# A change to a kernel

A Trainium2 kernel in raw Bass. Each change is traced through the code before it is run; then its result is given, and at the end why.

## The inputs

From the reference program:

~~~python
D_MODEL = 1024
BATCH = 1
SEQ = 512
DEPTH = 1
NSA_HEADS = 8
NSA_KV_GROUPS = 2
NSA_HEAD_DIM = 64
CMP_LEN = 32
CMP_STRIDE = 16
CMP_HIDDEN = 256
SEL_BLOCK = 64
SEL_TOPK = 16
WINDOW = 512
MLA_HEADS = 8
MLA_NOPE = 64
MLA_ROPE = 32
MLA_V = 64
MLA_Q_RANK = 384
MLA_KV_RANK = 256
ROPE_THETA = 10000.0
D_FF = 4 * D_MODEL
Q_BLOCK = 128
EPS = 1e-6
FORCE_BONUS = 1000.0
NSA_HG = NSA_HEADS // NSA_KV_GROUPS
NSA_Q_DIM = NSA_HEADS * NSA_HEAD_DIM
NSA_KV_DIM = NSA_KV_GROUPS * NSA_HEAD_DIM
IN_SPLITS = (NSA_Q_DIM, NSA_KV_DIM, NSA_KV_DIM, NSA_KV_DIM, NSA_KV_DIM, NSA_KV_DIM, NSA_KV_DIM,
             3 * NSA_HEADS, MLA_Q_RANK, MLA_KV_RANK, MLA_ROPE, D_MODEL, D_MODEL)
IN_DIM = sum(IN_SPLITS)
CHUNK = 64
HEAD_SIZE = 64
D_RWKV = D_MODEL
N_RWKV_HEADS = D_RWKV // HEAD_SIZE
D_CONV = D_MODEL
CONV_WIDTH = 31
D_DECAY_LORA = 64
D_AAA_LORA = 64
D_GATE_LORA = 128
D_FF_2 = 4 * D_MODEL
N_BRANCHES = 2
RMS_EPS = 1e-6
LN_EPS = 1e-5
GN_EPS = 64e-5
DECAY_OFFSET = 0.5
def setup_inputs(seed=0):
    out = dict(first_inputs(seed))
    for name, value in second_inputs(seed + 1).items():
        if name != "x":
            out[name + "_2"] = value
    return out
def setup_inputs(seed=0):
    import zlib
    import numpy as np
    out = dict(_drawn_inputs(seed))
    spreads = {}
    factors = {'b_ada': 2.791,
     'g_mix': 4.188,
     'pe_ck': 8.0,
     'pe_cv': 5.324,
     'g_cq': 8.0,
     'g_ckv': 7.805,
     'b_gate_2': 3.369,
     'aaa_a0_2': 3.689,
     'k_k_2': 28.258,
     'ln_x_g_2': 3.965,
     'ln_x_b_2': 8.0,
     'conv_b_2': 4.483,
     'conv_ln_g_2': 3.225,
     'conv_ln_b_2': 8.0,
     'norm_ff_g_2': 3.212}
    for name, (base, spread) in spreads.items():
        noise = np.random.default_rng([zlib.crc32(name.encode()), seed]).standard_normal(out[name].shape)
        drawn = base * np.exp(spread * noise) if base else spread * noise
        out[name] = __import__('jax').numpy.asarray(drawn.astype(out[name].dtype))
    for name, factor in factors.items():
        out[name] = (out[name] * factor).astype(out[name].dtype)
    return out
~~~

## The kernel

This version passes the check below. Parts that the changes do not touch are left out, as marked.

~~~python
from contextlib import ExitStack
import numpy as np
import concourse.bass as bass
from concourse import mybir
F32 = mybir.dt.float32
F32R = mybir.dt.float32r
ACT = mybir.ActivationFunctionType
ALU = mybir.AluOpType
P = 128
S = 512
D = 1024
KT = D // P
TT = S // P
DFF = 4 * D
NCH = DFF // D
H, G, DH = 8, 2, 64
HG = H // G
CL, CS, CHID = 32, 16, 256
NC = S // CS - CL // CS + 1
LP = CL * DH // P
MH, NOPE, ROPE, MV = 8, 64, 32, 64
DQK = NOPE + ROPE
QR, KVR = 384, 256
EPS = 1e-6
BIG = 1e30
RH, RN = 16, 64
CH = 64
NCK = S // CH
LEVELS = 5
CONV = 31
# ... lines 31 to 33 left out
NBANK = 7
OBANK = 7
NRAW, NHL = 4, 2
def vec_columns():
# ... lines 38 to 42 left out
    at, n = {}, 0
    for name, w in names:
        at[name] = n
# ... lines 46 to 59 stand in the diff
    out += [("split", f[1]) for f in rwkv_order() if f[0] == "part" and f[2] == 0]
    out += [("split", (n, m)) for n in ("pr", "pc") for m in range(KT)]
# ... lines 62 to 72 left out
def tile_ahead(j):
    k, r, v, g = (parts(what, 4) for what in (("rkv", j, 1), ("rkv", j, 0), ("rkv", j, 2), ("glu", j, 1)))
    return (k + [("lw2", j)] + r[:2] + [("mix", j, 1), ("scan", j)] + r[2:] + [("la2", j)] + v[:2] + [("mix", j, 0), ("kk", j)]
            + v[2:3] + [("lg2", j)] + v[3:] + [("kkss", j)] + g[:1] + [("mix", j, 2)] + g[1:2] + [("kkb", j)] + g[2:3] + [("bonus", j)]
            + g[3:] + [("at", j)])
def first_tile():
# ... lines 79 to 86 stand in the diff
        ahead = tile_ahead(j + 1) if j + 1 < KT else []
        last = parts(("glu", j + 1, 0), KT) if j + 1 < KT else []
# ... lines 89 to 114 left out
    gates = [f for m in range(16) for f in parts(("gate2", m), 1)]
# ... lines 116 to 120 left out
BLOCKS = weight_blocks()
BLOCK_AT = {what: b for b, (_, what) in enumerate(BLOCKS)}
SPLIT_AT = {}
for _b, (_kind, _what) in enumerate(BLOCKS):
    if _kind == "split":
        SPLIT_AT[_what] = len(SPLIT_AT)
# ... lines 127 to 130 left out
def attention_order(units):
    for i in range(len(units) + LAG_O):
        if i < len(units):
            yield "S", i
        if 0 <= i - LAG_T < len(units):
            yield "PT", i - LAG_T
# ... lines 137 to 154 stand in the diff
    for f in rwkv_order():
        if f[0] == "part" and f[3] == KT:
            out.append(f[1])
        elif f[0] in IN_BANKS:
# ... lines 159 to 165 left out
def bank_places():
    bank, turn, used, at = {}, {}, [0] * NBANK, [0, 0, 0]
# ... lines 168 to 171 left out
        elif name[0] in ("rkv", "glu", "gate2", "lora"):
# ... lines 173 to 177 left out
        bank[name], turn[name] = b, used[b]
# ... lines 179 to 191 left out
def split_order():
# ... lines 193 to 196 left out
    out += [("y2", m) for m in range(KT)] + [("ff2", k) for k in range(KT)]
    return out + [("hid", 2, c, m) for c in range(NCH) for m in range(KT)]
# ... lines 199 to 204 stand in the diff
    off = np.arange(S)[None, :] - (S - P)
    dist = (i - off).astype(f)
# ... lines 207 to 232 left out
CONSTS = {"rw": (2 + LEVELS + 1 + 1) * P, "eye_ones": 2 * P, "alibi": H * S, "cmpb": TT * H * NC, "causal": S, "rope": S}
def build_program(nc, io):
    x_in, vec_in, w_in, out = io["x"], io["vec"], io["w"], io["out"]
    ctx = ExitStack()
    with ctx:
        def sb(name, shape, dt=F32, at=ctx):
            return at.enter_context(nc.sbuf_tensor(name, shape, dt))
        def sem(name):
            return ctx.enter_context(nc.semaphore(name))
        x = sb("x", [P, KT, S])
        vec = sb("vec", [P, NVEC])
        eye_ones = sb("eye_ones", [P, 2 * P])
        eye, ones = eye_ones[:, 0:P], eye_ones[:, P:2 * P]
        raw = sb("raw", [P, NRAW, D])
        whi = sb("whi", [P, NHL, D], F32R)
        wlo = sb("wlo", [P, NHL, D], F32R)
        ah = sb("ah", [P, 2, KT, S], F32R)
        tmp = sb("tmp", [P, NTMP, S])
        sq = sb("sq", [P, 2, S])
        rstd = sb("rstd", [P, S])
        mod = sb("mod", [P, 48])
        modg = sb("modg", [P, 2 * KT])
# ... lines 255 to 258 left out
            cqh = sb("cqh", [P, 2, 5, S], F32R, at)
            zkr = sb("zkr", [P, S], F32, at)
# ... lines 261 to 263 left out
                qT = sb("qT", [P, H // 2, S], F32, nsa)
                ksd = sb("ksd", [P, G, S], F32, nsa)
                kwd = sb("kwd", [P, G, S], F32, nsa)
                vtok = sb("vtok", [P, 2, TT, P], F32, nsa)
                kcT = sb("kcT", [P, G * NC], F32, nsa)
                vc = sb("vc", [P, G * DH], F32, nsa)
                gates = sb("gates", [P, TT, 32], F32, nsa)
                alibi = sb("alibi", [P, H, S], F32, nsa)
                cmpb = sb("cmpb", [P, TT, H, NC], F32, nsa)
                sm = sb("sm", [P, 3, S], F32, nsa)
                pt = sb("pt", [P, 2, S], F32, nsa)
# ... lines 275 to 288 left out
        with ExitStack() as at:
            kcd = sb("kcd", [P, 2, G, S], F32, at)
            bkv = sb("bkv", [P, 2, LP, G * NC], F32, at)
            hid = sb("hid", [P, 2, 2, G * NC], F32, at)
            vT = sb("vT", [P, 2, S], F32, at)
            zd = sb("zd", [P, 5, S], F32, at)
        with ExitStack() as at:
            taken = [0]
            def work(name, cols):
                taken[0] += cols
                return sb(name, [P, cols], F32, at)
# ... lines 300 to 302 left out
            rkvp = work("rkvp", 2 * (S + 1))[:, :].rearrange("p (i s) -> p i s", i=2)
            rkv = work("rkv", 3 * S)[:, :].rearrange("p (i s) -> p i s", i=3)
# ... lines 305 to 311 stand in the diff
            ew, ewp = ewall[:, :, 1:], ewall[:, :, 0:CH]
            ewi = work("ewi", S)
            sw, cw, rate, kk = (work(n, S) for n in ("sw", "cw", "rate", "kk"))
            nrt, gnt = work("nrt", 2 * TT), work("gnt", 2 * TT)
            bv = work("bv", 2 * S)[:, :].rearrange("p (i s) -> p i s", i=2)
            gate = work("gate", 2 * S)[:, :].rearrange("p (i s) -> p i s", i=2)
# ... lines 318 to 325 left out
            btok, ktok, vtk = (work(n, S)[:, :].rearrange("p (t n) -> p t n", t=TT) for n in ("btok", "ktok", "vtk"))
            rp = work("rp", S)
# ... lines 328 to 333 stand in the diff
        level = [rw[:, (2 + lv) * P:(3 + lv) * P] for lv in range(LEVELS + 1)]
        heads = rw[:, (3 + LEVELS) * P:(4 + LEVELS) * P]
# ... lines 336 to 343 left out
        with ExitStack() as at:
            hidden = [sb(f"hidden{i}", [P, 2, KT, S], F32R, at) for i in range(2)]
        x_loaded, vec_loaded = sem("x_loaded"), sem("vec_loaded")
        const_loaded = {n: sem(f"{n}_loaded") for n in CONSTS}
        w_loaded = [sem(f"w_loaded{i}") for i in range(NRAW)]
        raw_used = sem("raw_used")
        hi_done, lo_done = sem("hi_done"), sem("lo_done")
        filled = sem("filled")
        emptied = [sem(f"emptied{i}") for i in range(NBANK)]
        dve_step, act_step = sem("dve_step"), sem("act_step")
# ... lines 354 to 359 stand in the diff
        o_hi, o_empty = sem("o_hi"), sem("o_empty")
        nope_done, rope_done, krot_done = sem("nope_done"), sem("rope_done"), sem("krot_done")
        xn_ready = sem("xn_ready")
        zeros_done = sem("zeros_done")
        lora_scaled, lh_ready = sem("lora_scaled"), sem("lh_ready")
        lw_loaded = [sem(f"lw_loaded{i}") for i in range(2)]
        pool_f = sem("pool_f")
        mu_ready = sem("mu_ready")
        cw_ready, exp_ready = sem("cw_ready"), sem("exp_ready")
        kk0_ready, kksq_ready, nrm_ready = sem("kk0_ready"), sem("kksq_ready"), sem("nrm_ready")
        kmod_ready, rk_ready, at_ready = sem("kmod_ready"), sem("rk_ready"), sem("at_ready")
# ... lines 371 to 375 left out
        conv_done, cen_ready, convn_ready = sem("conv_done"), sem("cen_ready"), sem("convn_ready")
# ... lines 377 to 379 left out
        def bank(name):
            return psum[:, BANK[name], :]
        def wait_filled(eng, name):
            eng.wait_ge(filled, FILL[name] + 1)
        def wait_emptied(eng, name):
            eng.wait_ge(emptied[BANK[name]], TURN[name] + 1)
        def emptied_by(ins, name):
            ins.then_inc(emptied[BANK[name]], 1)
        def vcol(name, k=0, n=1):
            return vec[:, VEC[name] + k:VEC[name] + k + n]
        def wait_loaded(eng, what):
            b = BLOCK_AT[what]
            eng.wait_ge(w_loaded[b % NRAW], 16 * (b // NRAW + 1))
        def raw_of(what):
# ... lines 394 to 399 stand in the diff
        @block.sync
        def _(sp):
            sp.dma_start(vec[:, :], vec_in).then_inc(vec_loaded, 16)
            sp.dma_start(x[:, :, :], x_in.rearrange("p (k s) -> p k s", k=KT)).then_inc(x_loaded, 16)
            sp.dma_start(eye_ones[:, :], io["eye_ones"]).then_inc(const_loaded["eye_ones"], 16)
            raws = 0
            for b, (kind, what) in enumerate(BLOCKS):
                if b >= NRAW:
# ... lines 408 to 420 stand in the diff
            sp.wait_ge(xn_ready, 2 * KT)
            sp.dma_start(out.rearrange("p (k s) -> p k s", k=KT), x[:, :, :]).then_inc(stored, 16)
            sp.wait_ge(stored, 16)
        @block.gpsimd
        def _(pool):
            low = [0]
            def weights_ahead(n):
                while low[0] <= min(n, len(SPLITS) - 1):
                    s = low[0]
                    pool.wait_ge(hi_done, s + 1)
                    pool.tensor_tensor(wlo[:, s % NHL, :], raw_of(SPLITS[s]), whi[:, s % NHL, :].bitcast(F32),
                                       ALU.subtract).then_inc(lo_done, 1)
                    low[0] += 1
# ... lines 434 to 489 left out
        def _(pe):
            fills = [0]
            def begin(name):
                assert FILL[name] == fills[0], (name, BANK_ORDER[fills[0]])
                fills[0] += 1
                free(name)
# ... lines 496 to 508 left out
            def product(name, what, a, kts, col0=0, event=None):
                s = SPLIT_AT[what]
                pe.wait_ge(lo_done, s + 1)
                begin(name)
                for i, k in enumerate(kts):
                    if event is not None:
# ... lines 515 to 527 stand in the diff
                begin(("ss", name))
                for k in range(tiles):
                    n = SQ_AT[name, k]
                    pe.wait_ge(sq_ready, n + 1)
                    mm = pe.matmul(bank(("ss", name)), ones, sq[:, n % 2, :], start=k == 0, stop=k == tiles - 1)
                    mm.then_inc(sq_used if k < tiles - 1 else filled, 1)
            def attention(tag, units, at):
                base = {"nsa": 0, "mla": len(NSA_UNITS)}[tag]
                for kind, u in attention_order(units):
# ... lines 537 to 542 left out
                    elif kind == "PT":
# ... lines 544 to 548 left out
                        mm.then_inc(filled, 1)
                    else:
# ... lines 551 to 556 left out
                        for kt, (v, n) in enumerate(vals):
                            mm = pe.matmul(psum[rows, OBANK, qt * P:qt * P + P], v, turned[0:n, u % 2, kt * P:kt * P + P],
# ... lines 559 to 585 stand in the diff
                for q in range(LP // 4):
                    wait_loaded(pe, ("ck", kv, q))
                    w = raw_of(("ck", kv, q))
                    for ht in range(2):
                        for i in range(4):
                            lp = 4 * q + i
                            mm = pe.matmul(bank(("ck", kv, ht))[:, 0:G * NC], w[:, i * CHID + ht * P:i * CHID + ht * P + P],
                                           bkv[:, kv, lp, :], start=lp == 0, stop=lp == LP - 1)
                        if q == LP // 4 - 1:
# ... lines 595 to 614 stand in the diff
                if br == 0:
# ... lines 616 to 643 left out
            pe.wait_ge(rope_done, MH)
            pe.wait_ge(krot_done, 1)
            for i in range(MH // 2):
                wait_emptied(pe, ("uk", i))
            for t in range(TT):
                wait_emptied(pe, ("uv", t))
# ... lines 650 to 659 stand in the diff
            def mlp(n, first):
# ... lines 661 to 669 left out
            for f in rwkv_order():
                kind, j = f[0], f[1]
                if kind == "part":
# ... lines 673 to 681 left out
                    if k1 == KT:
                        assert FILL[what] == fills[0], (what, BANK_ORDER[fills[0]])
                        fills[0] += 1
                        mm.then_inc(filled, 1)
# ... lines 686 to 689 left out
                elif kind not in ("opv", "opa", "ost"):
                    continue
                if kind in ("lw2", "la2", "lg2"):
                    pe.wait_ge(lw_loaded[j % 2], 16 * (j // 2 + 1))
                    pe.wait_ge(lh_ready, 3)
                    rows, cols, i = {"lw2": (slice(0, LORA), slice(0, P), 0), "la2": (slice(LORA, P), slice(0, P), 0),
                                     "lg2": (slice(0, P), slice(P, 2 * P), 1)}[kind]
                    mm = pe.matmul(b, lwt[rows, j % 2, cols], lh[rows, i, :], start=True, stop=True)
                elif kind == "kkss":
# ... lines 699 to 701 left out
                elif kind in ("kkb", "gnb"):
                    src = nrt if kind == "kkb" else gnt
                    pe.wait_ge(nrm_ready if kind == "kkb" else gnr_ready, j + 1)
# ... lines 705 to 844 left out
        def _(act):
            split = [0]
            def weights_ahead(n):
                while split[0] <= min(n, len(SPLITS) - 1):
                    s = split[0]
                    if SPLITS[s][0] == "lora":
                        act.wait_ge(lora_scaled, 1 + 2 * SPLITS[s][1] + (1 - SPLITS[s][2]))
                    else:
                        wait_loaded(act, SPLITS[s])
                    if s >= NHL:
                        act.wait_ge(filled, BLOCK_LAST[SPLITS[s - NHL]] + 1)
                    act.activation(whi[:, s % NHL, :], raw_of(SPLITS[s]), ACT.Copy).then_inc(hi_done, 1)
                    split[0] += 1
            def squares(name, src, wait):
                for k in range(dict(NORMS)[name]):
                    n = SQ_AT[name, k]
                    wait(k)
                    if n >= 2:
                        for nm, tiles in NORMS:
                            if n - 2 == SQ_AT[nm, tiles - 1]:
                                wait_filled(act, ("ss", nm))
                        used = sum(1 for e, (q, kk) in enumerate(SQ_AT) if e <= n - 2 and kk < dict(NORMS)[q] - 1)
                        act.wait_ge(sq_used, used)
                    act.activation(sq[:, n % 2, :], src[:, k, :], ACT.Square).then_inc(sq_ready, 1)
            def root(name):
                wait_emptied(act, ("ss", name))
                act.activation(rstd[:, :], rstd[:, :], ACT.Sqrt).then_inc(root_done, 1)
            def high(event, dst, bias=0.0):
                n = EVENT[event]
                act.wait_ge(pre_split, n + 1)
                act.activation(dst, tmp[:, n % NTMP, :], ACT.Identity, bias=bias).then_inc(hi_ready, 1)
            def empty(name, dst, src=None, **kw):
                wait_filled(act, name)
                emptied_by(act.activation(dst, bank(name) if src is None else src, kw.pop("func", ACT.Copy), **kw), name)
# ... lines 879 to 881 left out
            weights_ahead(NHL - 1)
# ... lines 883 to 932 stand in the diff
                per_pair = 2 * TT * (3 if tag == "nsa" else 1)
                for kind, u in attention_order(units):
                    if kind == "S":
# ... lines 936 to 938 left out
                        act.activation(probs[:, u % 3, 0:w], probs[:, u % 3, 0:w], ACT.Exp, bias=st[:, u % 3, 0:1],
                                       scale=-1.0, accum_out=st[:, u % 3, 1:2]).then_inc(exp_done, 1)
# ... lines 941 to 975 left out
            for m in range(KT):
# ... lines 977 to 982 stand in the diff
                high(("mlp", k), ah[:, 0, k, :], bias=mod[:, 24 + k:25 + k])
# ... lines 984 to 1009 left out
            for f in rwkv_order():
# ... lines 1011 to 1095 left out
                elif kind == "ost":
# ... lines 1097 to 1101 left out
                    act.activation(og, psum[:, OBANK, :], ACT.Copy).then_inc(og_ready, 1)
                elif kind == "gnm":
                    wait_emptied(act, f)
                    act.activation(sq[:, 1, :], og, ACT.Square).then_inc(gnsq_ready, 1)
                elif kind == "gnv":
                    wait_emptied(act, f)
                    act.activation(gnt[:, :], gnt[:, :], ACT.Sqrt).then_inc(gnroot_done, 1)
# ... lines 1109 to 1115 stand in the diff
            act.wait_ge(ao_back, 16)
            for k in range(KT):
# ... lines 1118 to 1132 stand in the diff
            for m in range(KT):
                weights_ahead(SPLIT_AT["pc", m] + 1)
# ... lines 1135 to 1139 left out
            squares("ff2", x, lambda k: wait_emptied(act, ("wo2", k)))
# ... lines 1141 to 1147 left out
        def _(dve):
# ... lines 1149 to 1153 left out
            def mean_square(name, n, eps=EPS):
                wait_filled(dve, ("ss", name))
                emptied_by(dve.tensor_scalar(rstd[:, :], bank(("ss", name)), 1.0 / n, eps, ALU.mult, ALU.add), ("ss", name))
            def inverse_root(name):
                dve.wait_ge(root_done, [n for n, _ in NORMS].index(name) + 1)
                step(dve.reciprocal(rstd[:, :], rstd[:, :]))
# ... lines 1160 to 1168 left out
                return tmp[:, n % NTMP, :]
# ... lines 1170 to 1212 stand in the diff
                def normalize(u):
                    h, qt, br = units[u]
# ... lines 1215 to 1220 left out
                    pr = probs[:, u % 3, 0:w]
                    if gate is None:
                        ins = dve.tensor_scalar(pr, pr, inv, None, ALU.mult)
                    else:
                        ins = dve.tensor_scalar(pr, pr, inv, gate(h, qt, br), ALU.mult, ALU.mult)
# ... lines 1226 to 1233 left out
                        emptied_by(dve.tensor_tensor_reduce(probs[:, u % 3, 0:w], bank(("S", tag, u))[:, 0:w], bias(h, qt, br),
                                                            1.0, 1e25, ALU.add, ALU.min, st[:, u % 3, 0:1]), ("S", tag, u))
# ... lines 1236 to 1254 left out
            dve.tensor_copy(kcat[64:96, 1:MH, :], kcat[64:96, 0:1, :].to_broadcast([32, MH - 1, S])).then_inc(krot_done, 1)
            for h in range(MH):
                wait_filled(dve, ("uq", h))
# ... lines 1258 to 1262 left out
                emptied_by(dve.scalar_tensor_tensor(rtmp[64:96, :], q[96:128, :], -DQK ** -0.5, rope[96:128, :], ALU.mult,
                                                    ALU.mult), ("uq", h))
# ... lines 1265 to 1271 stand in the diff
                    emptied_by(dve.tensor_tensor(sg[:, m, :], bank(("on", m)), sg[:, m, :], ALU.mult), ("on", m))
                    wait_filled(dve, ("om", m))
                    emptied_by(dve.tensor_tensor(sg[:, 8 + m, :], bank(("om", m)), sg[:, 8 + m, :], ALU.mult), ("om", m))
                    wait_emptied(dve, ("on", m))
                    wait_emptied(dve, ("om", m))
                    dve.tensor_tensor(slot(("y", m)), sg[:, m, :], sg[:, 8 + m, :], ALU.add).then_inc(pre_split, 1)
# ... lines 1278 to 1292 left out
                            dve.tensor_tensor(slot(("hid", n, c, m)), sq[:, e % 2, :], sq[:, e % 2, :], ALU.mult).then_inc(pre_split, 1)
# ... lines 1294 to 1315 left out
            def convolve(n):
                j, done = taps
                for w in range(done, min(done + n, CONV)):
                    src, tap, acc = upad[:, w:w + S], vcol("conv_w_2", 8 * w + j), x[:, j, :]
                    if w == 0:
                        ins = dve.tensor_scalar(acc, src, tap, vcol("conv_b_2", j), ALU.mult, ALU.add)
                    else:
                        ins = dve.scalar_tensor_tensor(acc, src, tap, acc, ALU.mult, ALU.add)
                    if w < CONV - 1:
                        step(ins)
                    else:
                        ins.then_inc(conv_done, 1)
                    taps[1] += 1
# ... lines 1329 to 1331 left out
            for f in rwkv_order():
# ... lines 1333 to 1486 left out
                elif kind == "gnend":
                    wait_filled(dve, ("gnb", j))
                    emptied_by(dve.scalar_tensor_tensor(og, og, vcol("ln_x_g_2", j), bank(("gnb", j)), ALU.mult, ALU.mult), ("gnb", j))
                    wait_emptied(dve, ("gnb", j))
                    step(dve.scalar_tensor_tensor(og, og, vcol("ln_x_b_2", j), bv[:, j % 2, :], ALU.add, ALU.add))
# ... lines 1492 to 1501 stand in the diff
                    dve.wait_ge(conv_done, KT)
                ins = dve.scalar_tensor_tensor(x[:, k, :], bank(("convmean",)), -1.0 / D, x[:, k, :], ALU.mult, ALU.add)
                if k < KT - 1:
                    ins.then_inc(cen_ready, 1)
# ... lines 1506 to 1539 left out
def tiles_of(w):
    k, n = w.shape
    return w.reshape(k // P, P, n).transpose(1, 0, 2).reshape(P, -1)
# ... lines 1543 to 1545 left out
    return a if a.shape[1] == n else np.concatenate([a, np.zeros((P, n - a.shape[1]), a.dtype)], 1)
def block_of(what, w):
# ... lines 1548 to 1554 stand in the diff
            return tiles_of(w_in[:, m * P:m * P + P])
# ... lines 1556 to 1560 left out
    if kind == "ck":
        src = w["w_ck1"] if what[1] == 0 else w["w_cv1"]
# ... lines 1563 to 1583 left out
    if kind in ("rkv", "glu"):
# ... lines 1585 to 1588 left out
    if kind in ("pr", "pc", "wo2"):
        src = w[{"pr": "w_rwkv_proj_2", "pc": "w_conv_proj_2", "wo2": "w_out_2"}[kind]]
        return tiles_of(src[:, what[1] * P:what[1] * P + P])
    _, n, c, m = what
# ... lines 1593 to 1609 left out
        elif name in ("mu_lora_2", "conv_w_2", "r_k_2"):
# ... lines 1611 to 1629 left out
~~~

## The check

Each version is built for the chip and then run in the instruction-level simulator with its race detector on. The run must end, and the outputs must be finite and agree with the reference within bounds. A version can fail by a data race, a semaphore race, a deadlock, NaN or inf, wrong values, a read of memory that it has not written, or a refusal by the build. The simulator fills memory that was never written with NaN and refuses most reads of bytes that still belong to an earlier tile.

## Change 1, to the kernel above

~~~diff
--- before.py
+++ after.py
@@ -46,14 +46,23 @@
         n += w
     return at, n
 VEC, NVEC = vec_columns()
+FRONT = [("z", 4), ("z", 5), ("z", 11), ("z", 12), ("ck", 0), ("z", 13), ("ck", 1), ("z", 14), ("ss", "cq"), ("kc",), ("z", 15), ("vc",),
+         ("z", 10), ("norm", "cq"), ("ss", "ckv"), ("z", 7), ("gt",), ("ada", 2), ("z", 9), ("norm", "ckv"), ("vt", 0), ("z", 6), ("vt", 1)]
+FRONT += [("z", m) for m in (8, 0, 1, 2, 3)] + [("ada", 3)]
+Z_ORDER = [f for f in FRONT if f[0] == "z"]
+def ada_beside(f):
+    n = Z_ORDER.index(f)
+    return "ada", 2 + n // KT, n % KT
 def weight_blocks():
-    out = [("raw", ("ada", n)) for n in range(16)]
+    out = [("raw", ("ada", s, k)) for s in range(2) for k in range(KT)]
+    for f in FRONT:
+        if f[0] == "z":
+            out += [("split", f), ("raw", ada_beside(f))]
+        elif f[0] == "ck":
+            out += [("raw", ("ck", f[1], q)) for q in range(LP // 4)]
+    out += [("split", ("uq", i)) for i in range(MH // 2)] + [("split", ("uk",)), ("split", ("uv",))]
     for m in range(16):
-        out.append(("split", ("z", m)))
-        out += [("raw", ("ada", 16 + 2 * m)), ("raw", ("ada", 17 + 2 * m))]
-    out += [("raw", ("ck", kv, q)) for kv in range(2) for q in range(LP // 4)]
-    out += [("split", ("uq", i)) for i in range(MH // 2)] + [("split", ("uk",)), ("split", ("uv",))]
-    out += [("split", ("gate", m)) for m in range(16)]
+        out += [("split", ("gate", m)), ("raw", ("ada", 4 + m // KT, m % KT))]
     out += [("split", ("nm", m)) for m in range(KT)]
     out += [("split", ("wo", m)) for m in range(KT)]
     out += mlp_blocks(1)
@@ -79,8 +88,8 @@
     k, r, v, g1, g0 = (parts(what, 1) for what in (("rkv", 0, 1), ("rkv", 0, 0), ("rkv", 0, 2), ("glu", 0, 1), ("glu", 0, 0)))
     last0, own0, last1, own1 = (parts(("lora", i, half), 1) for i in range(2) for half in (1, 0))
     return (k + [("scale", 0, 1)] + r + [("mix", 0, 1), ("scale", 0, 0)] + last0 + [("mix", 0, 0), ("scale", 1, 1)] + own0
-            + [("scale", 1, 0)] + last1 + [("hidden", 0)] + own1 + [("hidden", 1)] + v + [("mix", 0, 2)] + g1 + [("lw2", 0), ("la2", 0), ("scan", 0)]
-            + [("kk", 0), ("lg2", 0)] + g0 + [("kkss", 0), ("kkb", 0), ("bonus", 0), ("at", 0), ("re", 0)])
+            + [("scale", 1, 0), ("hidden", 0)] + last1 + [("lw2", 0), ("la2", 0)] + own1 + [("scan", 0), ("hidden", 1), ("kk", 0)]
+            + v + [("lg2", 0), ("kkss", 0), ("mix", 0, 2)] + g1 + [("kkb", 0)] + g0 + [("bonus", 0), ("at", 0), ("re", 0)])
 def rwkv_order():
     out = first_tile()
     for j in range(KT):
@@ -137,18 +146,18 @@
         if i >= LAG_O:
             yield "O", i - LAG_O
 def bank_order():
-    out = [("ada", n) for n in range(16)] + [("ss", "mix")]
-    for m in range(16):
-        out += [("z", m), ("ada", 16 + 2 * m), ("ada", 17 + 2 * m)]
-    out += [("vt", 0), ("vt", 1), ("gt",)]
-    out += [("ck", kv, ht) for kv in range(2) for ht in range(2)] + [("kc",), ("vc",)]
-    out += [("ss", "cq"), ("ss", "ckv")]
+    out = [("ss", "mix"), ("ada", 0), ("ada", 1)]
+    for f in FRONT:
+        if f[0] == "ck":
+            out += [("ck", f[1], ht) for ht in range(2)]
+        elif f[0] != "norm":
+            out.append(f)
     out += [(k, "nsa", u) for k, u in attention_order(NSA_UNITS) if k != "O"]
     out += [("uq", h) for h in range(MH)] + [("uk", i) for i in range(MH // 2)] + [("uv", t) for t in range(TT)]
     out += [(k, "mla", u) for k, u in attention_order(MLA_UNITS) if k != "O"]
-    out += [("gate", m) for m in range(16)]
+    out += [("gate", m) for m in range(11)] + [("ada", 4)] + [("gate", m) for m in range(11, 16)]
     for m in range(KT):
-        out += [("on", m), ("om", m)]
+        out += [("on", m), ("om", m)] + ([("ada", 5)] if m == 0 else [])
     out += [("wo", m) for m in range(KT)]
     out += [("ss", "mlp")] + [(f"fc{half}", 1, c, m) for half, c in mlp_order() for m in range(KT)]
     out += [("ss", "final"), ("ss", "mix2")]
@@ -199,6 +208,7 @@
 SPLIT_EVENTS = split_order()
 EVENT = {name: n for n, name in enumerate(SPLIT_EVENTS)}
 NTMP = 3
+ADA_AT = {what: n for n, what in enumerate(what for _, what in BLOCKS if what[0] == "ada")}
 def block1_constants():
     f = np.float32
     i = np.arange(P)[:, None]
@@ -305,7 +315,6 @@
             omu = work("omu", 48)
             lh = work("lh", 2 * S)[:, :].rearrange("p (i s) -> p i s", i=2)
             lwt = work("lwt", 4 * P)[:, :].rearrange("p (i n) -> p i n", i=2)
-            upad = work("upad", S + CONV - 1)
             arow = work("arow", 2 * S)[:, :].rearrange("p (t a n) -> p t a n", t=TT, a=2)
             bh, kh = work("bh", S), work("kh", S)
             ewall = work("ewall", NCK * (CH + 1))[:, :].rearrange("p (c n) -> p c n", c=NCK)
@@ -328,6 +337,7 @@
             pts = work("pts", NCK * P)[:, :].rearrange("p (c n) -> p c n", c=NCK)
             qs = work("qs", NCK * RN)[:, :].rearrange("p (c n) -> p c n", c=NCK)
             st = work("st", NCK * RN)[:, :].rearrange("p (c n) -> p c n", c=NCK)
+            upad = work("upad", S + CONV - 1)
             su = work("su", RN)
         usig, og, tf = tmp[:, 0, :], tmp[:, 1, :], tmp[:, 2, :]
         strict_incl = rw[:, 0:2 * P]
@@ -354,6 +364,7 @@
         sq_ready, sq_used = sem("sq_ready"), sem("sq_used")
         root_done = sem("root_done")
         pre_split, hi_ready, hl_ready = sem("pre_split"), sem("hi_ready"), sem("hl_ready")
+        ada_used = sem("ada_used")
         modg_ready = sem("modg_ready")
         bkv_ready = sem("bkv_ready")
         exp_done, p_ready, o_done = sem("exp_done"), sem("p_ready"), sem("o_done")
@@ -394,6 +405,9 @@
             return raw[:, BLOCK_AT[what] % NRAW, :]
         def spare(i):
             return (mb[1], mk[1])[i].rearrange("p t n -> p (t n)")
+        def ada_sum(s):
+            return (sm[:, 0:2, :], pt, sm[:, 0:2, :], pt, sq, sq)[s].rearrange("p a n -> p (a n)") if s in (0, 2) else \
+                (None, pt, None, pt, sq, sq)[s][:, :, :].rearrange("p a n -> p (a n)")
         def state(c):
             return qs[:, 0, :] if c == 1 else st[:, c, :]
         block = ctx.enter_context(nc.Block())
@@ -408,13 +422,15 @@
                     old_kind, old = BLOCKS[b - NRAW]
                     if old_kind == "split":
                         sp.wait_ge(lo_done, SPLIT_AT[old] + 1)
+                    elif old[0] == "ada":
+                        sp.wait_ge(ada_used, ADA_AT[old] + 1)
                     elif old[0] == "ck" and old[2] < LP // 4 - 1:
                         raws += 1
                         sp.wait_ge(raw_used, raws)
                     else:
-                        wait_filled(sp, old if old[0] != "ck" else ("ck", old[1], 1))
+                        wait_filled(sp, ("ck", old[1], 1))
                 sp.dma_start(raw[:, b % NRAW, :], w_in[b]).then_inc(w_loaded[b % NRAW], 16)
-                if what == ("ada", 15):
+                if what == ("ada", 1, KT - 1):
                     for n, t in (("rope", rope), ("causal", causal), ("cmpb", cmpb), ("alibi", alibi)):
                         dst = {"cmpb": "p a b c -> p (a b c)", "alibi": "p a b -> p (a b)"}.get(n)
                         sp.dma_start(t.rearrange(dst) if dst else t[:, :], io[n]).then_inc(const_loaded[n], 16)
@@ -515,13 +531,11 @@
                         pe.wait_ge(hl_ready, EVENT[event + (i,)] + 1)
                     mm = three(bank(name), s % NHL, slice(col0 + i * P, col0 + i * P + P), a, k, i == 0, i == len(kts) - 1)
                 mm.then_inc(filled, 1)
-            def ada(n):
-                what = ("ada", n)
-                wait_loaded(pe, what)
-                begin(what)
-                for k in range(KT):
-                    mm = pe.matmul(bank(what)[:, 0:1], raw_of(what)[:, k * P:k * P + P], vcol("c", k),
-                                   start=k == 0, stop=k == KT - 1)
+            def ada(s):
+                begin(("ada", s))
+                pe.wait_ge(ada_used, KT * (s + 1))
+                for n in range(KT):
+                    mm = pe.matmul(bank(("ada", s))[:, n:n + 1], ada_sum(s)[:, n * P:n * P + P], ones[:, 0:1], start=True, stop=True)
                 mm.then_inc(filled, 1)
             def sum_squares(name):
                 tiles = dict(NORMS)[name]
@@ -559,27 +573,7 @@
                                            start=br in (0, None) and kt == 0, stop=br in (2, None) and kt == len(vals) - 1)
                         mm.then_inc(o_done, 1)
             base_pair = {"nsa": 0, "mla": H // 2}
-            pe.wait_ge(vec_loaded, 16)
-            for n in range(16):
-                ada(n)
-            pe.wait_ge(const_loaded["eye_ones"], 16)
-            sum_squares("mix")
-            for m in range(16):
-                product(("z", m), ("z", m), ah, range(KT), event=("mix",) if m == 0 else None)
-                ada(16 + 2 * m)
-                ada(17 + 2 * m)
-            for i, m in enumerate((7, 9)):
-                begin(("vt", i))
-                wait_emptied(pe, ("z", m))
-                for t in range(TT):
-                    mm = pe.transpose(bank(("vt", i))[:, t * P:t * P + P], vT[:, i, t * P:t * P + P], eye)
-                mm.then_inc(filled, 1)
-            begin(("gt",))
-            wait_emptied(pe, ("z", 10))
-            for t in range(TT):
-                mm = pe.transpose(bank(("gt",))[:, t * 32:t * 32 + 32], gT[:, t * P:t * P + P], eye[0:32, 0:32])
-            mm.then_inc(filled, 1)
-            for kv in range(2):
+            def compressed_hidden(kv):
                 begin(("ck", kv, 0))
                 begin(("ck", kv, 1))
                 pe.wait_ge(bkv_ready, kv + 1)
@@ -595,20 +589,47 @@
                             mm.then_inc(filled, 1)
                         elif ht == 1:
                             mm.then_inc(raw_used, 1)
-            begin(("kc",))
-            for ht in range(2):
-                wait_emptied(pe, ("ck", 0, ht))
-                mm = pe.matmul(bank(("kc",))[:, 0:G * NC], vcol("w_ck2", ht * P, P), hid[:, 0, ht, :], start=ht == 0, stop=ht == 1)
-            mm.then_inc(filled, 1)
-            begin(("vc",))
-            for g in range(G):
-                for ht in range(2):
-                    wait_emptied(pe, ("ck", 1, ht))
-                    mm = pe.matmul(bank(("vc",))[0:NC, g * DH:g * DH + DH], hid[:, 1, ht, g * NC:g * NC + NC],
-                                   vcol("w_cv2", ht * DH, DH), start=ht == 0, stop=ht == 1)
-            mm.then_inc(filled, 1)
-            sum_squares("cq")
-            sum_squares("ckv")
+            pe.wait_ge(vec_loaded, 16)
+            pe.wait_ge(const_loaded["eye_ones"], 16)
+            sum_squares("mix")
+            ada(0)
+            ada(1)
+            for f in FRONT:
+                kind = f[0]
+                if kind == "z":
+                    product(f, f, ah, range(KT), event=("mix",) if f == Z_ORDER[0] else None)
+                elif kind == "ada":
+                    ada(f[1])
+                elif kind == "ck":
+                    compressed_hidden(f[1])
+                elif kind == "ss":
+                    sum_squares(f[1])
+                elif kind == "vt":
+                    begin(f)
+                    wait_emptied(pe, ("z", (7, 9)[f[1]]))
+                    for t in range(TT):
+                        mm = pe.transpose(bank(f)[:, t * P:t * P + P], vT[:, f[1], t * P:t * P + P], eye)
+                    mm.then_inc(filled, 1)
+                elif kind == "gt":
+                    begin(f)
+                    wait_emptied(pe, ("z", 10))
+                    for t in range(TT):
+                        mm = pe.transpose(bank(f)[:, t * 32:t * 32 + 32], gT[:, t * P:t * P + P], eye[0:32, 0:32])
+                    mm.then_inc(filled, 1)
+                elif kind == "kc":
+                    begin(f)
+                    for ht in range(2):
+                        wait_emptied(pe, ("ck", 0, ht))
+                        mm = pe.matmul(bank(f)[:, 0:G * NC], vcol("w_ck2", ht * P, P), hid[:, 0, ht, :], start=ht == 0, stop=ht == 1)
+                    mm.then_inc(filled, 1)
+                elif kind == "vc":
+                    begin(f)
+                    for g in range(G):
+                        for ht in range(2):
+                            wait_emptied(pe, ("ck", 1, ht))
+                            mm = pe.matmul(bank(f)[0:NC, g * DH:g * DH + DH], hid[:, 1, ht, g * NC:g * NC + NC],
+                                           vcol("w_cv2", ht * DH, DH), start=ht == 0, stop=ht == 1)
+                    mm.then_inc(filled, 1)
             def nsa_scores(h, qt, br):
                 rows = slice(64 * (h % 2), 64 * (h % 2) + 64)
                 q = qT[rows, h // 2, qt * P:qt * P + P]
@@ -650,10 +671,14 @@
             attention("mla", MLA_UNITS, (sm2, pt2, mla_scores, mla_values))
             for m in range(16):
                 product(("gate", m), ("gate", m), ah, range(KT))
+                if m == 10:
+                    ada(4)
             pe.wait_ge(o_empty, H // 2 + MH // 2)
             for m in range(KT):
                 product(("on", m), ("nm", m), oh, range(4))
                 product(("om", m), ("nm", m), oh, range(4, 8), col0=4 * P)
+                if m == 0:
+                    ada(5)
             for m in range(KT):
                 product(("wo", m), ("wo", m), yh, range(KT), event=("y",) if m == 0 else None)
             sum_squares("mlp")
@@ -883,50 +908,61 @@
             act.wait_ge(modg_ready, 1)
             for k in range(KT):
                 high(("mix", k), ah[:, 0, k, :], bias=mod[:, k:k + 1])
-            for m in range(16):
-                weights_ahead(min(SPLIT_AT["z", m] + 1, SPLIT_AT["z", 15]))
-                z = bank(("z", m))
+            latent = {"cq": (0, 3), "ckv": (3, 2)}
+            for f in FRONT:
+                kind = f[0]
+                if kind == "ss":
+                    k0, n = latent[f[1]]
+                    squares(f[1], zd[:, k0:k0 + n, :], lambda k: wait_emptied(act, ("z", 11 + k0 + k)))
+                elif kind == "norm":
+                    k0, n = latent[f[1]]
+                    root(f[1])
+                    for k in range(n):
+                        high((f[1], k), cqh[:, 0, k0 + k, :])
+                elif kind == "ck":
+                    for ht in range(2):
+                        empty(f + (ht,), hid[:, f[1], ht, :], bank(f + (ht,))[:, 0:G * NC], func=ACT.Silu)
+                elif kind == "kc":
+                    empty(f, kcT[:, :], bank(f)[:, 0:G * NC])
+                elif kind == "vc":
+                    empty(f, vc[0:NC, :], bank(f)[0:NC, 0:G * DH])
+                elif kind == "vt":
+                    empty(f, vtok[:, f[1], :, :].rearrange("p t n -> p (t n)"))
+                elif kind == "gt":
+                    empty(f, gates[:, :, :].rearrange("p t n -> p (t n)"), bank(f)[:, 0:TT * 32])
+                if kind != "z":
+                    continue
+                m = f[1]
+                weights_ahead(min(SPLIT_AT[f] + 1, SPLIT_AT[Z_ORDER[-1]]))
+                z = bank(f)
                 if m < 4:
-                    empty(("z", m), qT[:, m, :], scale=-DH ** -0.5)
+                    empty(f, qT[:, m, :], scale=-DH ** -0.5)
                 elif m in (4, 5):
-                    wait_filled(act, ("z", m))
+                    wait_filled(act, f)
                     for g in range(G):
                         rows = slice(64 * g, 64 * g + 64)
                         act.activation(kcd[0:64, m - 4, g, :], z[rows, :], ACT.Copy).then_inc(act_step, 1)
                         last = act.activation(kcd[64:128, m - 4, g, 0:S - 1], z[rows, 1:S], ACT.Copy)
                         if g < G - 1:
                             last.then_inc(act_step, 1)
-                    emptied_by(last, ("z", m))
+                    emptied_by(last, f)
                 elif m in (6, 8):
-                    wait_filled(act, ("z", m))
+                    wait_filled(act, f)
                     dst = ksd if m == 6 else kwd
                     for g in range(G):
                         for half in range(2):
                             last = act.activation(dst[64 * half:64 * half + 64, g, :], z[64 * g:64 * g + 64, :], ACT.Copy)
                             if (g, half) != (G - 1, 1):
                                 last.then_inc(act_step, 1)
-                    emptied_by(last, ("z", m))
+                    emptied_by(last, f)
                 elif m in (7, 9):
-                    empty(("z", m), vT[:, (m - 7) // 2, :])
+                    empty(f, vT[:, (m - 7) // 2, :])
                 elif m == 10:
-                    wait_filled(act, ("z", m))
+                    wait_filled(act, f)
                     act.activation(gT[:, :], z[0:32, :], ACT.Sigmoid).then_inc(act_step, 1)
-                    emptied_by(act.activation(zkr[64:128, :], z[64:128, :], ACT.Copy), ("z", m))
+                    emptied_by(act.activation(zkr[64:128, :], z[64:128, :], ACT.Copy), f)
                 else:
-                    empty(("z", m), zd[:, m - 11, :])
-            for i in range(2):
-                empty(("vt", i), vtok[:, i, :, :].rearrange("p t n -> p (t n)"))
-            empty(("gt",), gates[:, :, :].rearrange("p t n -> p (t n)"), bank(("gt",))[:, 0:TT * 32])
-            for kv in range(2):
-                for ht in range(2):
-                    empty(("ck", kv, ht), hid[:, kv, ht, :], bank(("ck", kv, ht))[:, 0:G * NC], func=ACT.Silu)
-            empty(("kc",), kcT[:, :], bank(("kc",))[:, 0:G * NC])
-            empty(("vc",), vc[0:NC, :], bank(("vc",))[0:NC, 0:G * DH])
-            for name, k0, n in (("cq", 0, 3), ("ckv", 3, 2)):
-                squares(name, zd[:, k0:k0 + n, :], lambda k: wait_emptied(act, ("z", 11 + k0 + k)))
-                root(name)
-                for k in range(n):
-                    high((name, k), cqh[:, 0, k0 + k, :])
+                    empty(f, zd[:, m - 11, :])
             weights_ahead(SPLIT_AT["uq", 0] + 1)
             def attention(tag, units, probs, turned, st):
                 base = {"nsa": 0, "mla": len(NSA_UNITS)}[tag]
@@ -977,6 +1013,7 @@
                 weights_ahead(SPLIT_AT["wo", m] + 1)
                 if m < KT - 1:
                     wait_filled(act, ("wo", m))
+            wait_filled(act, ("ada", 5))
             squares("mlp", x, lambda k: wait_emptied(act, ("wo", k)))
             root("mlp")
             for k in range(KT):
@@ -1109,7 +1146,6 @@
                 elif kind == "gnend":
                     act.wait_ge(ao_done, j + 1)
                     act.dma_start(ao_kept[j], ao[:, j % 2, :]).then_inc(ao_put[j % 2], 16)
-            act.wait_ge(conv_done, KT)
             for i in range(2):
                 act.wait_ge(ao_put[i], 16 * KT // 2)
             act.dma_start(aof[:, :, :], ao_kept.rearrange("k p s -> p k s")).then_inc(ao_back, 16)
@@ -1118,15 +1154,17 @@
                 act.activation(aoh[:, 0, k, :], aof[:, k, :], ACT.Copy).then_inc(ao_hi, 1)
             weights_ahead(SPLIT_AT["pr", 1])
             squares("conv", x, lambda k: act.wait_ge(cen_ready, k + 1) if k < KT - 1 else wait_emptied(act, ("convmean",)))
+            weights_ahead(SPLIT_AT["pr", 2])
             root("conv")
             act.wait_ge(ao_ready, KT)
+            weights_ahead(SPLIT_AT["pr", 3])
             for k in range(KT):
                 n = EVENT["conv", k]
                 act.wait_ge(convn_ready, k + 1)
                 act.wait_ge(hl_ready, n - NTMP + 1)
                 act.activation(tmp[:, n % NTMP, :], x[:, k, :], ACT.Silu, bias=vcol("conv_ln_b_2", k)).then_inc(pre_split, 1)
                 high(("conv", k), coh[:, 0, k, :])
-                weights_ahead(SPLIT_AT["pr", k] + 1)
+                weights_ahead(SPLIT_AT["pr", min(k + 4, KT - 1)])
             act.wait_ge(pre_split, EVENT["conv", KT - 1] + 1)
             act.wait_ge(x_put, 16)
             act.dma_start(x[:, :, :].rearrange("p k s -> p (k s)"), x_kept).then_inc(x_back, 16)
@@ -1170,43 +1208,67 @@
             def normed(name, n, src, gain, dst, k0, tiles, bias=None):
                 mean_square(name, n)
                 inverse_root(name)
+                normalize_tiles(name, src, gain, dst, k0, tiles, bias)
+            def normalize_tiles(name, src, gain, dst, k0, tiles, bias=None):
                 for k in range(tiles + 1):
                     if k < tiles:
                         dve.scalar_tensor_tensor(slot((name, k)), src[:, k, :], gain(k), rstd[:, :], ALU.mult,
                                                  ALU.mult).then_inc(pre_split, 1)
                     if k:
                         low((name, k - 1), dst[:, 0, k0 + k - 1, :], dst[:, 1, k0 + k - 1, :], bias(k - 1) if bias else 0.0)
-            def ada(n):
-                wait_filled(dve, ("ada", n))
-                emptied_by(dve.tensor_tensor(mod[:, n:n + 1], bank(("ada", n))[:, 0:1], vcol("b_ada", n), ALU.add), ("ada", n))
+            def ada_take(s, k):
+                what = ("ada", s, k)
+                n = ADA_AT[what]
+                wait_loaded(dve, what)
+                if k == 0:
+                    if s in (2, 3, 5):
+                        wait_filled(dve, ("ada", {2: 0, 3: 1, 5: 4}[s]))
+                    ins = dve.tensor_scalar(ada_sum(s), raw_of(what), vcol("c", k), None, ALU.mult)
+                else:
+                    dve.wait_ge(ada_used, n)
+                    ins = dve.scalar_tensor_tensor(ada_sum(s), raw_of(what), vcol("c", k), ada_sum(s), ALU.mult, ALU.add)
+                ins.then_inc(ada_used, 1)
+            def ada_done(s):
+                wait_filled(dve, ("ada", s))
+                emptied_by(dve.tensor_tensor(mod[:, KT * s:KT * s + KT], bank(("ada", s))[:, 0:KT], vcol("b_ada", KT * s, KT), ALU.add),
+                           ("ada", s))
             dve.wait_ge(vec_loaded, 16)
-            for n in range(16):
-                ada(n)
-            for n in range(KT, 2 * KT):
-                wait_emptied(dve, ("ada", n))
+            for k in range(KT):
+                ada_take(0, k)
+            mean_square("mix", D)
+            for k in range(KT):
+                ada_take(1, k)
+                if k == 2:
+                    inverse_root("mix")
+            ada_done(0)
+            ada_done(1)
+            wait_emptied(dve, ("ada", 1))
             dve.scalar_tensor_tensor(modg[:, 0:KT], mod[:, KT:2 * KT], 1.0, vcol("g_mix", 0, KT), ALU.add,
                                      ALU.mult).then_inc(modg_ready, 1)
             dve.wait_ge(modg_ready, 1)
-            normed("mix", D, x, lambda k: modg[:, k:k + 1], ah, 0, KT, lambda k: mod[:, k:k + 1])
-            for m in range(16):
-                ada(16 + 2 * m)
-                ada(17 + 2 * m)
-            wait_emptied(dve, ("ada", 39))
-            dve.scalar_tensor_tensor(modg[:, KT:2 * KT], mod[:, 32:40], 1.0, vcol("g_mlp", 0, KT), ALU.add,
-                                     ALU.mult).then_inc(modg_ready, 1)
-            for kv, pe_name in enumerate(("pe_ck", "pe_cv")):
-                wait_emptied(dve, ("z", 4 + kv))
-                for g in range(G):
-                    for hi in range(2):
-                        src = kcd[:, kv, g, hi * CS:hi * CS + NC * CS].rearrange("p (c r) -> p r c", r=CS)[:, ::2, :]
-                        pe8 = vcol(pe_name, 8 * hi, 8).unsqueeze(2).to_broadcast([P, 8, NC])
-                        last = dve.tensor_tensor(bkv[:, kv, 8 * hi:8 * hi + 8, g * NC:g * NC + NC], src, pe8, ALU.add)
-                        if (g, hi) != (G - 1, 1):
-                            last.then_inc(dve_step, 1)
-                            steps[0] += 1
-                last.then_inc(bkv_ready, 1)
-            normed("cq", QR, zd, lambda k: vcol("g_cq", k), cqh, 0, 3)
-            normed("ckv", KVR, zd[:, 3:5, :], lambda k: vcol("g_ckv", k), cqh, 3, 2)
+            normalize_tiles("mix", x, lambda k: modg[:, k:k + 1], ah, 0, KT, lambda k: mod[:, k:k + 1])
+            for f in FRONT:
+                kind = f[0]
+                if kind == "z":
+                    ada_take(*ada_beside(f)[1:])
+                elif kind == "ada":
+                    ada_done(f[1])
+                elif kind == "ck":
+                    kv = f[1]
+                    wait_emptied(dve, ("z", 4 + kv))
+                    for g in range(G):
+                        for hi in range(2):
+                            src = kcd[:, kv, g, hi * CS:hi * CS + NC * CS].rearrange("p (c r) -> p r c", r=CS)[:, ::2, :]
+                            pe8 = vcol(("pe_ck", "pe_cv")[kv], 8 * hi, 8).unsqueeze(2).to_broadcast([P, 8, NC])
+                            last = dve.tensor_tensor(bkv[:, kv, 8 * hi:8 * hi + 8, g * NC:g * NC + NC], src, pe8, ALU.add)
+                            if (g, hi) != (G - 1, 1):
+                                last.then_inc(dve_step, 1)
+                                steps[0] += 1
+                    last.then_inc(bkv_ready, 1)
+                elif f == ("norm", "cq"):
+                    normed("cq", QR, zd, lambda k: vcol("g_cq", k), cqh, 0, 3)
+                elif f == ("norm", "ckv"):
+                    normed("ckv", KVR, zd[:, 3:5, :], lambda k: vcol("g_ckv", k), cqh, 3, 2)
             def attention(tag, units, probs, st, bias, gate):
                 base = {"nsa": 0, "mla": len(NSA_UNITS)}[tag]
                 per_pair = 2 * TT * (3 if tag == "nsa" else 1)
@@ -1265,7 +1327,16 @@
                 wait_emptied(dve, ("uq", h))
                 dve.tensor_tensor(qcat[64:96, h, :], qcat[64:96, h, :], rtmp[64:96, :], ALU.add).then_inc(rope_done, 1)
             attention("mla", MLA_UNITS, sm2, stat2, lambda h, qt, br: causal[:, S - P - qt * P:S], None)
+            for m in range(16):
+                ada_take(4 + m // KT, m % KT)
+                if m == 12:
+                    ada_done(4)
+            wait_emptied(dve, ("ada", 4))
+            dve.scalar_tensor_tensor(modg[:, KT:2 * KT], mod[:, 32:40], 1.0, vcol("g_mlp", 0, KT), ALU.add,
+                                     ALU.mult).then_inc(modg_ready, 1)
             for m in range(KT + 1):
+                if m == 2:
+                    ada_done(5)
                 if m < KT:
                     wait_emptied(dve, ("gate", 8 + m))
                     wait_filled(dve, ("on", m))
@@ -1492,10 +1563,10 @@
                     if j >= 2:
                         dve.wait_ge(ao_put[j % 2], 16 * (j // 2))
                     dve.tensor_tensor(ao[:, j % 2, :], og, gate[:, j % 2, :], ALU.mult).then_inc(ao_done, 1)
-            convolve(CONV)
             for k in range(KT):
                 dve.wait_ge(ao_hi, k + 1)
                 dve.tensor_tensor(aoh[:, 1, k, :], aof[:, k, :], aoh[:, 0, k, :].bitcast(F32), ALU.subtract).then_inc(ao_ready, 1)
+            convolve(CONV)
             wait_filled(dve, ("convmean",))
             for k in range(KT):
                 if k == KT - 1:
@@ -1548,7 +1619,7 @@
     kind = what[0]
     w_in = w["w_in"]
     if kind == "ada":
-        return tiles_of(w["w_ada"][:, what[1] * P:what[1] * P + P])
+        return w["w_ada"][what[2] * P:what[2] * P + P, what[1] * D:what[1] * D + D]
     if kind == "z":
         m = what[1]
         if m < 10:
~~~

### Trace

1. The diff, hunk by hunk.
 - `FRONT`, `Z_ORDER`, `ada_beside`, `weight_blocks`: a new weight stream, with ada blocks keyed `("ada", s, k)`.
 - `first_tile`: `lw2`, `la2`, `scan`, `hidden`, `kk` and `v` are reordered.
 - `bank_order`: follows FRONT, with six `("ada", s)` fills.
 - `ADA_AT`, semaphore `ada_used` and `ada_sum`, which borrows `sm`, `pt` and `sq`.
 - `upad` moves to after `st` in the rwkv work area.
 - SP: raw slots that held ada blocks are released on `ada_used`.
 - PE: `ada(s)` is eight one-column matmuls against `ones`, and the front follows FRONT.
 - PE: `ada(4)` comes after gate 10 and `ada(5)` after on/om 0.
 - ACT: the front is reordered, a wait for ada 5 precedes `squares("mlp")`, the `conv_done` wait is removed, and the `pr` splits run further ahead.
 - DVE: `ada_take`, `ada_done`, the FRONT loop, the gate-phase takes, and `convolve(CONV)` after the `aoh` low parts.
 - Host: ada blocks are now rows k by columns s of `w_ada`.

2. Ada arithmetic. Block `(s, k)` is `w_ada[128k:128k+128, 1024s:1024s+1024]`, shape [128, 1024], the size of a raw slot. DVE accumulates `raw * c[:, k]` in fp32. PE takes `ada_sum(s)[:, n*P:n*P+P]` as lhsT and `ones[:, 0:1]` as rhs, so column n is the partition sum for output 1024s + 128n + m. `mod[:, 8s+n]` is the old layout. Each column is a lone start/stop matmul; the Trainium skill states that the first-matmul flag clears bits and not data, so earlier columns survive. There are 6 × 8 = 48 blocks, as before. The operands are legal.

3. Are the borrowed sums overwritten while PE reads them? Sum 0 is in `sm` (2 × 512 columns), 1 in `pt`, 2 in `sm`, 3 in `pt`, 4 and 5 in `sq`. At k == 0, `wait_filled(dve, ("ada", {2: 0, 3: 1, 5: 4}[s]))` covers sums 2, 3 and 5. Sum 4 writes `sq` after DVE's `mean_square("ckv")` waited for the last earlier reader. The next writer of `sq` is ACT's `squares("mlp")`, behind `wait_filled(act, ("ada", 5))`. Within a sum, `dve.wait_ge(ada_used, n)` with n = ADA_AT is exactly the earlier takes. `ada_used` has one incrementer. This closes.

4. Does SP's ring of four stall in the front? Blocks 0-15 are ada, 16 z4, 18 z5, 20 z11, 22 z12, 24-27 ck0, 28 z13, 30-33 ck1, 34 z14. ACT at z12 splits z13, whose block 28 needs slot 24, released by ck0 q0 (`raw_used` 1). PE reaches ck0 after z12; DVE's own wait in the ck branch is for z4 emptied, already done by ACT. For z14, block 34 needs block 30 and `raw_used` 4: three from ck0 and one from ck1. Block 31 waits for `("ck", 0, 1)` filled. No cycle appears here.

5. At the start, ACT's `weights_ahead(NHL - 1)` needs block 18, whose slot held block 14, ada (1, 6). DVE takes that after `inverse_root("mix")`, which needs ACT's root. Does ACT split before its root? The printed lines after `weights_ahead` go straight to `modg_ready` and the high parts, so the root lies in the three omitted lines before the split. That order makes progress.

6. Gate phase. DVE at m = 8 waits for ada 4, which PE fills after gate 10 with `ada_used` at least 40, reached after m = 7. Gate 10's block precedes ada m = 10 in the stream; its slot needs gate 8's low part, and m = 9's slot needs m = 7 used. Gate 10 can therefore load and be split while DVE waits, and PE then fills ada 4. Ada 5 is filled after om 0 and taken at DVE's m == 2; on 1 and om 1 do not need it. Bank assignment is left out, so only these dependencies are checked.

7. The new first tile, in issue order: k parts, scale (0,1), r parts, mix, scale (0,0), last0, mix, scale (1,1), own0, scale (1,0), hidden 0, last1, `("lw2", 0), ("la2", 0)`, own1, scan, hidden 1. In the old order both hidden events preceded lw2. PE walks `for f in rwkv_order():` in program order, with the part products and lw2 in the one loop.

8. What does PE wait for at lw2? The printed lines, untouched by the diff, are `if kind in ("lw2", "la2", "lg2"):` then `pe.wait_ge(lw_loaded[j % 2], 16 * (j // 2 + 1))` and `pe.wait_ge(lh_ready, 3)`. The count is 3 for all three kinds, although lw2 and la2 read `lh[.., 0, :]` and only lg2 reads `lh[:, 1, :]`.

9. Can `lh_ready` reach 3 before hidden 1? The increments stand in omitted lines. From the printed ones: `lh` has two slots; slot 0 is used as row halves `0:LORA` and `LORA:P` by lw2 and la2, and slot 1 as a whole by lg2. Since the passing code guards lg2 with the same 3 and no other visible wait on `lh`, slot 1's production must be among the three: two halves from hidden 0 and one from hidden 1 fits exactly. If hidden 0 alone supplied 3, lg2's wait would protect nothing of slot 1.

10. What does hidden 1 need? It consumes the `("lora", 1, ...)` products. Own1, `parts(("lora", 1, 0), 1)`, is placed after lw2 on PE. So PE stands at lw2 with `lh_ready` at 2, own1 behind it is never issued, its final `filled` increment never comes, hidden 1 never runs, and the third increment never arrives. PE's queue cannot pass its own wait. In the old order own1 and hidden 1 came first, so the same wait was met. This is a cycle on every schedule.

11. Remaining places, briefly. Removing `act.wait_ge(conv_done, KT)` lets `aof` and `aoh` be written before the last convolution, which reads `upad` and writes `x`; `upad` moved towards the end of the work area, presumably clear of them, but the alias lines are left out. `conv_done` is still awaited by DVE before `x` is centred, and `x_back` follows `convn_ready`. The convolution lies past the point where PE stops, so it cannot be met first.

12. Weighing. The front and the ada rewrite close on their counts. The decisive fault is lw2 before hidden 1 with the wait still at 3; its only uncertainty is the omitted split of the three increments, which lg2's guard fixes well. The forecast is a deadlock of PE at lw2 for tile 0, with the other engines stalling behind it.

Verdict before the run: it deadlocks (chance of passing: 6 in 100).

### Result

The version deadlocked.

~~~text
DeadlockException: Deadlock detected!
simulate(): machine quiescent with 20 timeline(s) still parked — deadlock:
  core 0 I-14969: parked on SemWait { wait: SyncWait { sync_type: semaphore, id: 115, ant_name: Some("filled"), wait_mode: sem_ge_imm, wait_value: Some(419), wait_reg: None }, receive_overhead_ns: 8 }
  core 0 I-18177: parked on SemWait { wait: SyncWait { sync_type: semaphore, id: 116, ant_name: Some("emptied0"), wait_mode: sem_ge_imm, wait_value: Some(60), wait_reg: None }, receive_overhead_ns: 7 }
  core 0 I-424: parked on SemWait { wait: SyncWait { sync_type: semaphore, id: 114, ant_name: Some("lo_done"), wait_mode: sem_ge_imm, wait_value: Some(125), wait_reg: None }, receive_overhead_ns: 0 }
[cut]
~~~

## Trying a fix

Step 10 found it. The wait for `filled` 419 is the fill of `("lw2", 0)`, counted over the new `bank_order`. `emptied0` 60 and `lo_done` 125 likely stand downstream; PE's wait is in the cut part. Only `lg2` needs all three increments.

~~~diff
--- before.py
+++ after.py
@@ -717,5 +717,5 @@
                 if kind in ("lw2", "la2", "lg2"):
                     pe.wait_ge(lw_loaded[j % 2], 16 * (j // 2 + 1))
-                    pe.wait_ge(lh_ready, 3)
+                    pe.wait_ge(lh_ready, 3 if kind == "lg2" else 2)
                     rows, cols, i = {"lw2": (slice(0, LORA), slice(0, P), 0), "la2": (slice(LORA, P), slice(0, P), 0),
                                      "lg2": (slice(0, P), slice(P, 2 * P), 1)}[kind]
~~~

Both halves of `lh[:, 0, :]` likely give the first two increments. For tile 0 the third needs `own1`, issued by PE after these waits, so it cannot stand in for a half. `lg2` keeps 3 and follows hidden 1. The main risks are a different split of the increments, and the moved `convolve(CONV)`, which no run has reached yet, and `upad`, whose aliases are left out. Chance of passing: 70 in 100.

The patched version passed the check.

The pass bears out that two `lh_ready` increments come before own1; it does not test the moved convolution alone, and the patched version was not run on a chip. The patch cures the fault and gives up no part of the change. The try's count of 419 and its reading of the `lh` halves rest on guesses at left-out lines. No other printed place needs mending.

## Why change 1 failed

The rule is that a wait cannot be met by work queued behind it on the same engine. It comes from the code's order, since PE walks `rwkv_order()` in one program; the Trainium skill's page on debugging hangs names unsatisfiable semaphore waits as a cause. Before the change both `hidden` events stood before `lw2`, which protected the shared count. A chip would hang too; not run.

The trace in hindsight. Steps 7 to 10 decided it. Step 9 rested on left-out increments of `lh_ready`; the deadlock at 3 and the pass with 2 agree with its split of two and one.

Step 11 is false where it says `conv_done` is "still awaited by DVE before `x` is centred". The printed wait stands under `if k == KT - 1:`, so it precedes only the last of the eight tiles; the others follow `wait_filled(dve, ("convmean",))`.

Step 5 relied on the three omitted lines before the split, and step 6 left the banks unchecked. The patched version keeps those parts unchanged and passes, which settles both doubts for the simulator. The block numbers in step 4 and the 40 in step 6 recount correctly.

To carry over. When a reorder moves a consumer ahead of some producers, recount each wait the consumer keeps: a shared threshold sized for all producers deadlocks if a remaining one depends on work queued behind the wait on the same engine.
